# A change to a kernel

A Trainium2 kernel in Tile. Each change is traced through the code before it is run; then its result is given, and at the end why.

## The inputs

From the reference program:

~~~python
D_MODEL = 1024
BATCH = 1
SEQ = 1024
DEPTH = 1
CHUNK = 64
Q_BLOCK = 128
HEAD_DIM = 64
FOX_HEADS = 8
DSA_HEADS = 8
IDX_HEADS = 8
IDX_DIM = 32
TOPK_MAX = 256
ROPE_THETA = 500000.0
ROPE_FRACTION = 4
D_FF = 2816
N_SUBLAYERS = 3
NORM_EPS = 1e-6
FOX_WIDTH = FOX_HEADS * HEAD_DIM
DSA_WIDTH = DSA_HEADS * HEAD_DIM
IN_SIZES = (FOX_WIDTH, FOX_WIDTH, FOX_WIDTH, FOX_HEADS, DSA_WIDTH, HEAD_DIM, HEAD_DIM, IDX_HEADS * IDX_DIM, IDX_DIM, IDX_HEADS, D_MODEL, D_MODEL)
D_IN = sum(IN_SIZES)
kernel_name = 'hybrid_fox_dsa_macaron_block'
_drawn_inputs = setup_inputs
def setup_inputs(seed: int = 0) -> dict:
    key = jax.random.key(seed)
    ks = jax.random.split(key, 24)
    L = DEPTH
    def nrm(k, shape, fan_in, gain=1.0):
        return jax.random.normal(k, shape, jnp.float32) * (gain * fan_in ** -0.5)
    x = jax.random.normal(ks[0], (BATCH, SEQ, D_MODEL), jnp.float32)
    c = jax.random.normal(ks[1], (BATCH, D_MODEL), jnp.float32)
    offsets = jax.random.randint(ks[2], (BATCH, 1), 0, 1024) * CHUNK
    positions = (offsets + jnp.arange(SEQ, dtype=jnp.int32)[None, :]).astype(jnp.int32)
    ada_w = nrm(ks[3], (L, D_MODEL, 3 * N_SUBLAYERS * D_MODEL), D_MODEL, 0.5)
    ada_b = 0.02 * jax.random.normal(ks[4], (L, 3 * N_SUBLAYERS * D_MODEL), jnp.float32)
    norm_g = 1.0 + 0.05 * jax.random.normal(ks[5], (L, N_SUBLAYERS, D_MODEL), jnp.float32)
    ffn1_w1 = nrm(ks[6], (L, D_MODEL, D_FF), D_MODEL)
    ffn1_w3 = nrm(ks[7], (L, D_MODEL, D_FF), D_MODEL)
    ffn1_w2 = nrm(ks[8], (L, D_FF, D_MODEL), D_FF)
    w_in = nrm(ks[9], (L, D_MODEL, D_IN), D_MODEL)
    fox_f_bias = 2.0 + 0.1 * jax.random.normal(ks[10], (L, FOX_HEADS), jnp.float32)
    fox_qk_g = 1.0 + 0.05 * jax.random.normal(ks[11], (L, 2, HEAD_DIM), jnp.float32)
    dsa_qk_g = 1.0 + 0.05 * jax.random.normal(ks[12], (L, 2, HEAD_DIM), jnp.float32)
    w_br_fox = nrm(ks[13], (L, FOX_WIDTH, D_MODEL), FOX_WIDTH)
    w_br_dsa = nrm(ks[14], (L, DSA_WIDTH, D_MODEL), DSA_WIDTH)
    w_out = nrm(ks[15], (L, D_MODEL, D_MODEL), D_MODEL)
    ffn2_w1 = nrm(ks[16], (L, D_MODEL, D_FF), D_MODEL)
    ffn2_w3 = nrm(ks[17], (L, D_MODEL, D_FF), D_MODEL)
    ffn2_w2 = nrm(ks[18], (L, D_FF, D_MODEL), D_FF)
    return {'x': x, 'c': c, 'positions': positions, 'ada_w': ada_w, 'ada_b': ada_b,
            'norm_g': norm_g, 'ffn1_w1': ffn1_w1, 'ffn1_w3': ffn1_w3, 'ffn1_w2': ffn1_w2,
            'w_in': w_in, 'fox_f_bias': fox_f_bias, 'fox_qk_g': fox_qk_g, 'dsa_qk_g': dsa_qk_g,
            'w_br_fox': w_br_fox, 'w_br_dsa': w_br_dsa, 'w_out': w_out,
            'ffn2_w1': ffn2_w1, 'ffn2_w3': ffn2_w3, 'ffn2_w2': ffn2_w2}
def setup_inputs(seed=0):
    import zlib
    import numpy as np
    out = dict(_drawn_inputs(seed))
    spreads = {}
    factors = {'ada_b': 3.705, 'norm_g': 4.454, 'fox_f_bias': 64.0, 'fox_qk_g': 8.0, 'dsa_qk_g': 8.0}
    for name, (base, spread) in spreads.items():
        noise = np.random.default_rng([zlib.crc32(name.encode()), seed]).standard_normal(out[name].shape)
        drawn = base * np.exp(spread * noise) if base else spread * noise
        out[name] = jnp.asarray(drawn.astype(out[name].dtype))
    for name, factor in factors.items():
        out[name] = (out[name] * factor).astype(out[name].dtype)
    return out
~~~

## The kernel

This version passes the check below. Parts that the changes do not touch are left out, as marked.

~~~python
from contextlib import ExitStack
import numpy as np
import concourse.bass as bass
import concourse.tile as tile
from concourse import mybir
F32 = mybir.dt.float32
F32R = mybir.dt.float32r
BF16 = mybir.dt.bfloat16
U32 = mybir.dt.uint32
I32 = mybir.dt.int32
U16 = mybir.dt.uint16
AF = mybir.ActivationFunctionType
# ... lines 13 to 17 left out
T = 1024
FF = 2816
NF = FF // 128
H = 512
EPS = 1e-6
BIG = 1e30
# ... lines 24 to 31 left out
def split(k, hi, lo, src, act=True):
# ... lines 33 to 48 left out
    for _ in range(3):
# ... lines 50 to 52 left out
class SquareSum:
    def __init__(self, k, eng=None):
        self.k, self.acc, self.eng = k, None, eng or k.nc.gpsimd
    def add(self, x):
        nc = self.k.nc
        sq = t512(self.k, name="nsq" if self.acc else "nacc")
        nc.scalar.activation(sq, x, AF.Square)
        if self.acc:
            self.eng.tensor_add(self.acc, self.acc, sq)
        else:
            self.acc = sq
def norm_rms(k, acc, tmp, ptile):
    nc = k.nc
    ps = ptile()
    for b in range(4):
        nc.tensor.matmul(ps[:, b:b + 1], acc[:, b * 128:b * 128 + 128], k.ones_col, start=True, stop=True)
    return norm_root(k, ps[:, 0:4], tmp)
# ... lines 70 to 75 left out
def norm_spread(k, r, ptile):
    rb = ptile()
    for b in range(4):
        k.nc.tensor.matmul(rb[:, b * 128:b * 128 + 128], r[:, b:b + 1].to_broadcast([128, 128]), k.ident,
                           start=True, stop=True)
    return rb
def norm_apply(k, s, hf, x, rb, cs=range(8)):
    nc = k.nc
    if cs[0] == 0:
        k.hh[hf], k.hl[hf] = [], []
    u = {}
    def scaled(c):
        u[c] = t512(k, name="nt")
        nc.vector.tensor_mul(u[c], x[c][hf], rb)
    scaled(cs[0])
    for c in cs:
        if c + 1 in cs:
            scaled(c + 1)
        t = u[c]
        nc.scalar.activation(t, t, AF.Identity, scale=k.A[:, s * 8 + c:s * 8 + c + 1],
                             bias=k.mod[:, 3 * s * 8 + c:3 * s * 8 + c + 1])
        a, b = k.h_tile(hf), k.h_tile(hf)
        split(k, a, b, t)
        k.hh[hf].append(a)
        k.hl[hf].append(b)
class Ring:
    def __init__(self, *pools):
        self.split = [(p, n) for p, n, _ in pools for _ in range(n)]
        self.raws = [(p, n) for p, _, n in pools for _ in range(n)]
        self.i = self.j = 0
    def raw(self):
        p, n = self.raws[self.j % len(self.raws)]
        self.j += 1
        return p.tile([128, D], F32, tag="wr", name="wr", bufs=n)
    def pair(self):
        p, n = self.split[self.i % len(self.split)]
        self.i += 1
        return tuple(p.tile([128, D], F32R, tag=t, name=t, bufs=n) for t in ("wh", "wl"))
def load_w(k, src, n):
    nc = k.nc
    raw = k.w.raw()
    nc.sync.dma_start(raw[:, :n], src)
    hi, lo = k.w.pair()
    nc.scalar.activation(hi[:, :n], raw[:, :n], AF.Copy)
    k.lo_eng.tensor_sub(lo[:, :n], raw[:, :n], hi[:, :n].bitcast(F32))
    return hi, lo
def t512(k, dt=F32, name="t", home="c"):
    p, tag, n = k.homes[home]
    return p.tile([128, H], dt, tag=tag, name=name, bufs=n)
class Halves:
    def __init__(self, k, pool, halves, engines):
        self.k, self.pool, self.halves, self.engines, self.n = k, pool, halves, engines, 0
    def split(self, src):
        nc = self.k.nc
        hi, lo = (self.pool.tile([128, H], F32R, tag=t, name=t, bufs=self.halves) for t in ("wh", "wl"))
        nc.scalar.activation(hi, src, AF.Copy)
        self.engines[self.n % len(self.engines)].tensor_sub(lo, src, hi.bitcast(F32))
        self.n += 1
        return hi, lo
    def raw(self, src, i, home="c", name="wr"):
        t = t512(self.k, name=name, home=home)
        self.k.nc.sync.dma_start(t, src[:, i * H:i * H + H])
        return t
def part4(w, c):
    s = slice(c % 4 * 128, c % 4 * 128 + 128)
    return w[c // 4][0][:, s], w[c // 4][1][:, s]
def proj_t(k, ps, w, hf):
    hi, lo = w
    for c in range(8):
        cs = slice(c * 128, c * 128 + 128)
# ... lines 146 to 152 stand in the diff
        hi, lo = w[c // 2] if len(w) == 4 else w[c]
        j = c % 2 * n if len(w) == 4 else 0
        cs = slice(j, j + n)
        mm3(k, ps, k.hh[hf][c][:, o:o + 128], k.hl[hf][c][:, o:o + 128], hi[:, cs], lo[:, cs], c == 0, c == 7)
# ... lines 157 to 164 left out
def rope_tables(k, pos_i, room, inv_t):
# ... lines 166 to 169 left out
    nc.vector.tensor_copy(pf, pos_i)
# ... lines 171 to 177 left out
    for rnd, step in enumerate((4096.0, 1.0, 1.0)):
# ... lines 179 to 213 left out
NA = 432
# ... lines 215 to 219 left out
    nc.vector.tensor_reduce(v, sq, axis=AX.X, op=ALU.add)
# ... lines 221 to 230 left out
def small_parts(k, p, tmp, ps_t):
# ... lines 232 to 234 left out
    sq = tmp.tile([128, T], F32, tag="ir", name="dksq", bufs=2)[:, 0:512]
# ... lines 236 to 288 left out
    for h0 in (0, 2, 4, 6):
# ... lines 290 to 320 left out
def topk(k, tmp):
# ... lines 322 to 328 left out
    for qb in qbs:
# ... lines 330 to 333 left out
        lo, hi = s16[:, :, 0], s16[:, :, 1]
        hs[qb], ls[qb] = (tmp.tile([128, n], U16, name=f"tk{x}{qb}") for x in "hl")
        a = tmp.tile([128, T], U16, tag="tka", name="tka", bufs=1)[:, :n]
        nc.vector.tensor_scalar(a, hi, 32768.0, 65535.0, op0=ALU.is_ge, op1=ALU.mult)
# ... lines 338 to 391 left out
        nc.vector.tensor_scalar(y, s, t, BIG, op0=ALU.is_lt, op1=ALU.mult)
# ... lines 393 to 398 left out
def group(k, src, n, ptile, wide, done, weight=1.9):
# ... lines 400 to 409 left out
    for i in range(4):
        hi, lo = next(src)
        for tk in range(8):
# ... lines 413 to 415 left out
            for c in range(2):
                hh, hl = (t[hf][2 * i + c][:, o:o + 128] for t in (k.hh, k.hl))
                cs = slice(c * n, c * n + n)
# ... lines 419 to 424 left out
def squares(k, tmp, v, t, tk):
    sq = tmp.tile([128, 512], F32, tag="fsq", name="fsq", bufs=1)
# ... lines 427 to 429 left out
def fox_group(k, p, tmp, src, pr, ptile, wide=False):
# ... lines 431 to 433 left out
    def done(tk, ps):
        nc.scalar.activation(t[:, tk, :], ps[:, :384], AF.Copy)
        if tk % 2:
            later(k, 1, lambda: squares(k, tmp, v, t, tk))
# ... lines 438 to 441 left out
def dq_group(k, p, tmp, src, g, ptile, weight):
# ... lines 443 to 445 left out
    def done(tk, ps):
        nc.scalar.activation(t[:, tk, :], ps[:, :256], AF.Copy)
        if tk % 2:
            later(k, 1, lambda: squares(k, tmp, v, t, tk))
# ... lines 450 to 466 left out
class Ahead:
    def __init__(self, k, parts, n):
        self.k, self.parts, self.q, self.n = k, list(parts), [], n
        self.fill(n)
    def fill(self, n):
# ... lines 472 to 500 left out
def q_stacks(k, src, gain, ps_t):
    nc = k.nc
    out = [k.ap0.tile([128, T], F32R, tag="qs", name="qs", bufs=4) for _ in range(2)]
    for hf in range(2):
# ... lines 505 to 508 left out
        for h in range(2):
            own, oth = slice(h * 64, h * 64 + 64), slice(64 - h * 64, 128 - h * 64)
            hi, lo = out[h][own, sl], out[h][oth, sl]
# ... lines 512 to 545 left out
def att_scores(k, p, hd, j, ps2):
    nc = k.nc
    pr = []
    for qb in (2 * j, 2 * j + 1):
# ... lines 550 to 553 left out
        for i in range(n):
            o = ps[:, i * 512:i * 512 + m]
            last = hd.diag and i == n - 1
# ... lines 557 to 570 left out
def att_values(k, p, hd, j, pr, ps_t, ps_y):
    nc = k.nc
    py = ps_y()
# ... lines 574 to 583 left out
    last = None
    for g in range(j + 1):
        pt = ps_t(F32)
        if g == j:
            hi, lo = k.pz[k.pz_i % len(k.pz)]
            k.pz_i += 1
            pairs, sl = ((1, 1, 1), (2, 0, 0), (3, 0, 1)), slice(128, 512)
        else:
            hi = p.tile([128, H], F32R, tag="pth", name="pth", bufs=3)
            lo = p.tile([128, H], F32R, tag="ptl", name="ptl", bufs=3)
            pairs, sl = ((0, 0, 0), (1, 0, 1), (2, 1, 0), (3, 1, 1)), slice(0, 512)
# ... lines 595 to 602 left out
        last = (g, hi, lo)
# ... lines 604 to 655 left out
        for hi, hd in enumerate(heads):
# ... lines 657 to 664 left out
        for _ in prep:
            pass
    yield from att_values(k, p, *pend, ps_t, ps_y)
class ModHalf:
    def __init__(self, k, i, h, bank):
        self.k, self.i, self.h, self.bank, self.raws, self.n = k, i, h, bank, [], 0
# ... lines 671 to 676 left out
    def add(self, n=1):
        k, nc = self.k, self.k.nc
        for kc in range(self.n, self.n + n):
            c = k.cond[:, kc:kc + 1]
            if kc == 0:
                self.acc = t512(k, name="macc")
                nc.vector.tensor_scalar(self.acc, self.raws[0], c, None, op0=ALU.mult)
            else:
                nc.vector.scalar_tensor_tensor(self.acc, self.raws[kc], c, self.acc, op0=ALU.mult, op1=ALU.add)
        self.n += n
    def columns(self):
        t = self.bank()
        for b in range(4):
            self.k.nc.tensor.matmul(t[:, b:b + 1], self.acc[:, b * 128:b * 128 + 128], self.k.ones_col, start=True, stop=True)
        mod_done(self.k, self.i, t, 4 * self.h, 4)
# ... lines 692 to 704 left out
    def steps(self, d_row):
        k, nc = self.k, self.k.nc
        for n in range(8):
            self.load(n + 2)
            self.add()
            yield
        hi, lo = (t512(k, F32R, "mh") for _ in range(2))
        split(k, hi, lo, self.acc)
        for _ in range(10):
            yield
        t = self.bank()
        for j, m in enumerate((hi, lo)):
            nc.tensor.matmul(t[0:1, :], k.ones_r, m, start=j == 0, stop=j == 1)
        r = t512(k, name="mrow")
        nc.scalar.activation(r[0:1, :], t[0:1, :], AF.Copy)
        yield
        d = d_row[self.i][self.h]
        nc.sync.dma_start(d, r[0:1, :])
        yield
        cols = k.c.tile([128, 4], F32, tag="mcol", name="mcol", bufs=2)
        nc.sync.dma_start(cols, d.rearrange("o (b p) -> p (o b)", p=128))
        yield
        mod_done(k, self.i, cols, 4 * self.h, 4)
def side_by_side(gens):
    gens, on, n = list(gens), [], 0
    while gens or on:
        if gens and n % 8 == 0:
            on.append(gens.pop(0))
        for g in list(on):
            if next(g, on) is on:
                on.remove(g)
        n += 1
        yield
# ... lines 738 to 747 left out
PAIRS = NF // 2
class Operands:
    def __init__(self, k, s, x):
        self.k, self.s, self.x, self.rb = k, s, x, [None, None]
        k.B = {n: [] for n in ("b11", "b21", "b22", "t1", "t2", "t3", "t4")}
# ... lines 753 to 755 left out
    def pair(self, name, src, shift=None, home="c"):
# ... lines 757 to 763 left out
        k.B[name].append((a, b))
    def scale(self, c, hf):
        t, i = self.x[c][hf], self.s * 8 + c
        self.k.nc.vector.scalar_tensor_tensor(t, t, self.k.A[:, i:i + 1], self.rb[hf], op0=ALU.mult, op1=ALU.mult)
    def block(self, c):
        self.scale(c, 0)
        self.pair("b11" if c < 4 else "b21", self.x[c][0], self.shift(c), "h0")
    def first(self):
        for c0 in (0, 4):
            for c in range(4):
                self.block(c0 + c)
            yield
    def second(self):
# ... lines 777 to 779 left out
        nc.vector.tensor_sub(d, k.mod[:, i + 4:i + 8], k.mod[:, i:i + 4])
        t2, t3 = [], []
        def sums(c):
            t3.append(t512(k, name="t3"))
            t2.append(t512(k, name="t2"))
            nc.vector.tensor_sub(t3[c], x[c + 4][1], x[c][1])
            nc.vector.tensor_add(t2[c], x[c][0], t3[c])
            self.pair("t2", t2[c], self.shift(c + 4), "h1")
# ... lines 788 to 797 stand in the diff
            nc.vector.tensor_sub(x[c + 4][0], x[c + 4][0], t2[c])
        yield
        for c in range(4):
            nc.vector.tensor_sub(x[c][1], x[c][1], x[c][0])
# ... lines 802 to 804 left out
            self.pair("t4", x[c + 4][0])
        yield
        for c in range(4):
            self.pair("b22", x[c + 4][1], self.shift(c + 4))
# ... lines 809 to 819 stand in the diff
                (self.a11, self.a12)[h][m] = self.wq.raw(self.w13[self.i, :, m], h, home)
    def load2(self):
        for m in range(2):
            self.a21[m], self.a22[m] = (self.wq.raw(self.w13[self.i + PAIRS, :, m], h) for h in range(2))
    def sum32(self, eng):
        sub = eng.tensor_sub
        for m in range(2):
            sub(self.a21[m], self.a11[m], self.a21[m])
            self.s2[m] = t512(self.k, name="s2")
            sub(self.s2[m], self.a22[m], self.a21[m])
    def sum14(self, eng):
        for m in range(2):
            eng.tensor_add(self.a11[m], self.a11[m], self.s2[m])
# ... lines 833 to 838 stand in the diff
        s = slice(c * 128, c * 128 + 128)
        mm3(self.k, ps, w[0][:, s], w[1][:, s], *self.k.B[b][c], c == 0, c == 3)
    def product(self, src, b):
        if self.opened:
            return self.opened.pop(0)
        w, ps = self.weight(src), self.bank()
        for c in range(4):
            self.block(ps, w, b, c)
        return ps
    def tile(self):
        return t512(self.k, name="z")
    def store(self, n, t):
# ... lines 851 to 856 stand in the diff
            nc.vector.tensor_add(out, ps, t)
            return out
        def result(m, j, t):
            if m == 0:
# ... lines 861 to 867 stand in the diff
        for m in range(2):
            u[m] = tile()
            nc.scalar.activation(u[m], product(self.a11[m], "b11"), AF.Copy)
            yield
        for m in range(2):
            result(m, "b11", plus(tile(), product(self.a12[m], "b21"), u[m]))
            yield
        for m in range(2):
            plus(u[m], product(self.s2[m], "t2"), u[m])
            yield
        for m in range(2):
            v[m] = plus(tile(), product(self.a21[m], "t3"), u[m])
            yield
        for m in range(2):
            ps = product(self.a11[m], "t1")
# ... lines 883 to 885 left out
        for m in range(2):
            result(m, "b21", plus(v[m], product(self.a22[m], "t4"), v[m]))
            yield
        for m in range(2):
            result(m, "b12", plus(u[m], product(self.a12[m], "b22"), u[m]))
            if m == 1:
# ... lines 892 to 894 left out
                nc.vector.tensor_sub(g["b12"], g["b12"], g["b11"])
                store("t1", g["b12"])
                t2 = tile()
                nc.vector.tensor_add(t2, g["b11"], t)
# ... lines 899 to 903 left out
def up_all(k, pairs, head, order, steps, ahead, extra, again=False):
    nc = k.nc
    order = order + [(i, n) for i in range(head) for n in range(4, 14)] + [(i, n) for i in range(head, PAIRS) for n in range(14)]
    def stores(last):
        while k.stores and (last or k.stores[0][0] <= k.up_step):
            _, d, t = k.stores.pop(0)
# ... lines 910 to 933 stand in the diff
class Down:
    ORDER = (("a11", "b11", None), ("a12", "b21", "s3"), ("s2", "t2", "s2"), ("a11", "t3", "s1"), ("a22", "t4", "s4"),
             ("a21", "t1", None), ("a12", "b22", None))
    LEAD = 6
    def __init__(self, k, s, w2, wq, bank, d_g, homes, x_in, done):
        self.k, self.s, self.w2, self.wq, self.bank, self.d_g, self.done = k, s, w2, wq, bank, d_g, done
        self.a = {n: [None] * PAIRS for n in ("a11", "a12", "a21", "a22", "s2")}
# ... lines 941 to 947 stand in the diff
    def loads(self, upto):
        while self.loaded < min(upto, 7 * PAIRS):
            p, q = divmod(self.loaded, PAIRS)
            for n in (("a11",), ("a12", "a21"), ("a22",), (), (), (), ())[p]:
                self.load_a(n, q)
            t = self.g[p, q] = t512(self.k, name="g")
            self.k.nc.sync.dma_start(t, self.d_g[q, OPERANDS.index(self.ORDER[p][1])])
            for n, m in {0: [(q - 5, 0)] if q >= 5 else [], 2: [(q, 1)], 3: [(4 + q, 1), (4 + q, 0)]}.get(p, []):
                if n < (4 if p < 3 else 8):
                    t = self.x[n][m] = t512(self.k, name="xc")
                    self.x_in(t, n, m)
            self.loaded += 1
    def sum(self, n, q):
        a, nc = {m: t[q] for m, t in self.a.items()}, self.k.nc
        if n == "s3":
            nc.vector.tensor_sub(a["a11"], a["a11"], a["a21"])
        elif n == "s2":
            t = self.a["s2"][q] = t512(self.k, name="s2")
            nc.vector.tensor_sub(t, a["a22"], a["a11"])
        elif n == "s1":
            nc.vector.tensor_add(a["a21"], a["a21"], a["a22"])
        elif n == "s4":
            nc.vector.tensor_sub(a["a12"], a["a12"], a["s2"])
    def add(self, i, j, d, ps):
# ... lines 972 to 979 stand in the diff
            add(0, 0, d, u[d])
        elif p == 1:
            add(0, 0, d, ps)
            done(self.x[d][0], d, 0)
# ... lines 984 to 990 left out
        elif p == 4:
            add(1, 0, d, ps)
            done(self.x[4 + d][0], 4 + d, 0)
        elif p == 5:
            add(0, 1, d, ps)
            add(1, 1, d, ps)
            done(self.x[4 + d][1], 4 + d, 1)
        else:
            add(0, 1, d, ps)
            done(self.x[d][1], d, 1)
    def run(self, steps={}):
        k = self.k
        for p, (first, _, early) in enumerate(self.ORDER):
            ps = [self.bank() for _ in range(4)]
            ops = []
            def mms(d, q):
                w, m = ops[q]
                c = slice(d * 128, d * 128 + 128)
                mm3(k, ps[d], w[0][:, c], w[1][:, c], *m, q == 0, q == PAIRS - 1)
            together = PAIRS - 3 if p == 6 else PAIRS
# ... lines 1011 to 1016 stand in the diff
                w = self.wq.split(self.a[first][q])
                ops.append((w, self.wq.split(self.g.pop((p, q)))))
                if early not in (None, "s2"):
                    self.sum(early, q)
                if q < together:
                    for d in range(4):
                        mms(d, q)
            for d in range(4):
# ... lines 1025 to 1030 stand in the diff
    for br in range(2):
        for pr in range(4):
            a = p.tile([128, T], F32R, tag="yw", name="yh", bufs=16)
            b = p.tile([128, T], F32R, tag="yw", name="yl", bufs=16)
            for hf in range(2):
                sl = slice(hf * H, hf * H + H)
# ... lines 1037 to 1039 left out
            y.append((a, b))
    m = [[None] * 8, [None] * 8]
    for d0 in range(0, 8, 2):
        raws = [[k.wq.raw(wbr[d0 + i], j, "g") for j in range(2)] for i in range(2)]
        w = [[k.wq.split(t) for t in r] for r in raws]
        ps = {}
        for br in range(2):
            for i in range(2):
                for hf in range(2):
                    ps[br, i, hf] = q = pt1()
                    for kb in range(4):
                        sl = slice(hf * H, hf * H + H)
# ... lines 1052 to 1088 left out
    at = [0] * len(gens)
# ... lines 1090 to 1094 left out
    for g, _ in gens:
        for _ in g:
            pass
def beside(gen, n, main, total):
    done, sum_ = 0, 0.0
# ... lines 1100 to 1104 left out
    for _ in gen:
# ... lines 1106 to 1111 left out
    for _ in gen:
# ... lines 1113 to 1115 left out
        with tc.high_priority(offset=1500):
# ... lines 1117 to 1121 left out
def chain(*gens):
    for g in gens:
        yield from g
def layer(tc, xT, c, pos, ada_w, ada_b, ng, inv, w13a, w2a, w_a, w_f, w_q, w_g, fb, fg, dg, wbr, wout, w13b, w2b, out):
    with ExitStack() as es:
        k = K()
        k.nc = nc = tc.nc
        def pool(stack, name, **kw):
            if kw.get("space") != DRAM:
                kw["reuse_waits"] = "tile"
            return stack.enter_context(tc.tile_pool(name=name, bufs=1, **kw))
# ... lines 1133 to 1150 left out
        k.ident = cst([128, 128], F32, "ident")
        k.ident_r = cst([128, 128], F32R, "ident_r")
        k.ident_b = cst([128, 128], BF16, "ident_b")
        k.causal_b = cst([128, 128], BF16, "causal_b")
        k.mod = cst([128, 72], F32, "mod")
# ... lines 1156 to 1162 left out
        d_x = dram([8, 128, T], "d_x")
        d_row = [[dram([1, H], f"d_row{i}{h}") for h in range(2)] for i in range(9)]
        k.d_na = dram([8, 128, NA], "d_na")
        k.d_dkv = dram([128, 8, 128], "d_dkv")
        k.d_f = dram([8, T], "d_f")
        k.d_qkv = [dram([128, 8, 384], f"d_qkv{i}") for i in range(4)]
        k.d_dq = [dram([128, 8, 128], f"d_dq{i}") for i in range(4)]
        k.d_gate = dram([16, 128, T], "d_gate")
        k.d_y = [[dram([128, T], f"d_y{b}{i}") for i in range(4)] for b in range(2)]
# ... lines 1172 to 1180 stand in the diff
            bank = lambda: pp.tile([128, H], F32, tag="b", name="b", bufs=8)
            x = [[t512(k, name="x") for _ in range(2)] for _ in range(8)]
            rms = [None, None]
# ... lines 1184 to 1190 stand in the diff
            def opened(c):
# ... lines 1192 to 1197 stand in the diff
                k.ada_b = const_in([128, 72], "ada_b", ada_b)
                k.ng = const_in([128, 24], "ng", ng)
                on = t512(k, name="on")[:, 0:128]
                nc.gpsimd.memset(on, 1.0)
                nc.gpsimd.affine_select(k.ident, on, pattern=[[-1, 128]], compare_op=ALU.is_equal, fill=0.0, base=0,
                                        channel_multiplier=1)
                for n in range(8):
                    mod[1, 0].load(n + 1)
                    mod[0, 0].load(n + 1)
                for i in range(4):
                    pairs[i].load1("c", (0,))
                sq = SquareSum(k, nc.vector)
                for i in range(8):
                    sq.add(x[i][0])
                wq.engines = [nc.gpsimd]
                ps = bank()
                for b in range(4):
                    nc.tensor.matmul(ps[:, b:b + 1], sq.acc[:, b * 128:b * 128 + 128], k.ones_col, start=True, stop=True)
                mod[1, 0].add(2)
                rms[0] = norm_root(k, ps[:, 0:4], rp)
                mod[1, 0].add(6)
                ops.rb[0] = norm_spread(k, rms[0], bank)
# ... lines 1220 to 1226 stand in the diff
                    p.opened = [bank() for _ in range(2)]
# ... lines 1228 to 1263 stand in the diff
                g2 = const_in([128, 2], "g2", fg)
# ... lines 1265 to 1334 stand in the diff
                nc.sync.dma_start(k.d_na[tk], t[:, :NA])
            def first(tk):
                ps = bank()
                proj_n(k, ps[:, :NA], wa, NA, tk)
# ... lines 1339 to 1342 left out
            stats(1)
            first(3)
            rb = norm_spread(k, rms[1], bank)
            ps = [bank() for _ in range(4)]
            for c in range(8):
                norm_apply(k, 1, 1, down.x, rb, [c])
                for b in range(4):
                    o = slice(b * 128, b * 128 + 128)
                    mm3(k, ps[b][:, :NA], k.hh[1][c][:, o], k.hl[1][c][:, o], *wa[c], c == 0, c == 7)
# ... lines 1352 to 1358 stand in the diff
        k.mask = {qb: sp.tile([128, (qb + 1) * 128], BF16, name=f"mk{qb}") for qb in range(2)}
        for qb in range(2):
            nc.gpsimd.memset(k.mask[qb], 0.0)
            nc.gpsimd.memset(k.mask[qb][0:64, qb * 128 + 64:qb * 128 + 128], BIG)
        k.thr = sp.tile([128, 6], F32, name="thr")
        with ExitStack() as ph:
            fp = pool(ph, "fox")
            ip = pool(ph, "idx")
            pp = pool(ph, "ps2", space=PSUM)
            pj = lambda: pp.tile([128, H], F32, tag="pj", name="pj", bufs=2)
            pt = lambda dt: pp.tile([128, H], dt, tag="pt", name="pt", bufs=2)
            p2 = lambda: pp.tile([128, T], F32, tag="p2", name="p2", bufs=2)
            k.na = ip.tile([128, 8, NA], F32, name="na")
# ... lines 1372 to 1374 left out
            g0 = chain(fox_group(k, fp, fp, w_f[0], 0, pj), fox_group(k, fp, fp, w_f[1], 1, pj))
            weave((index_scores(k, ip, ip, pt, p2), 9), (g0, 18))
            while k.tails:
                tick(k)
        k.ap0 = pool(s3, "att0")
        with ExitStack() as ph:
            fp = pool(ph, "fox2")
            tp = pool(ph, "topk")
            pq = pool(ph, "ps2b", space=PSUM)
            pj = lambda: pq.tile([128, H], F32, tag="pj", name="pj", bufs=8)
# ... lines 1385 to 1400 left out
            py = lambda: pp.tile([128, H], F32, tag="py", name="py", bufs=2)
# ... lines 1402 to 1420 left out
        bank = lambda: pp.tile([128, H], F32, tag="b", name="b", bufs=8)
        with ExitStack() as ph:
# ... lines 1423 to 1427 left out
            rp = pool(ph, "rms", side="right")
# ... lines 1429 to 1433 left out
            sq, rms = [SquareSum(k), SquareSum(k)], [None, None]
            ops = Operands(k, 2, x)
            pairs = [UpPair(k, i, w13b, wq, bank, d_g[1]) for i in range(PAIRS)]
            def load_x(j):
# ... lines 1438 to 1442 left out
            def squares(hf):
                for i in range(8):
                    sq[hf].add(x[i][hf])
            def stats(hf):
                rms[hf] = norm_rms(k, sq[hf].acc, rp, bank)
            def spread(hf):
                ops.rb[hf] = norm_spread(k, rms[hf], bank)
            def of_dve():
                wq.engines = [nc.vector]
            halves = [ops.first(), ops.second()]
            more = lambda hf: next(halves[hf], None)
            rest = side_by_side(ModHalf(k, 7, h, bank).steps(d_row) for h in range(2))
            steps = {
                0: [lambda: load_x(0)], 3: [lambda: load_x(1)], 8: [lambda: squares(0)], 9: [lambda: stats(0)],
                10: [lambda: keep(0), lambda: spread(0)],
                11: [lambda: more(0), pairs[0].load1], 12: [lambda: more(0), pairs[0].load2],
                13: [pairs[1].load1, lambda: pairs[0].sum32(nc.gpsimd)], 14: [pairs[2].load1, of_dve]}
            for n in range(9):
                steps.setdefault(n, []).append(lambda: [next(rest, None) for _ in range(4)])
            mixer_out(k, m, x, wout, bank, steps)
# ... lines 1463 to 1477 stand in the diff
def _nat(w):
    n = w.shape[1]
    return np.ascontiguousarray(w.reshape(4, 2, 128, n).transpose(0, 2, 1, 3).reshape(4, 128, 2 * n))
def _cols(w):
    n = w.shape[0] // 128
    return np.ascontiguousarray(w.reshape(n, 128, -1, 128).transpose(2, 1, 0, 3).reshape(-1, 128, n * 128))
def layout(x, c, positions, ada_w, ada_b, norm_g, ffn1_w1, ffn1_w3, ffn1_w2, w_in, fox_f_bias, fox_qk_g, dsa_qk_g,
# ... lines 1485 to 1489 left out
    return {
# ... lines 1491 to 1497 left out
        "w13a": _up(ffn1_w1[0], ffn1_w3[0]),
        "w2a": con(ffn1_w2[0].reshape(NF, 128, D)),
        "w_a": _nat(np.concatenate([iq, ik, dk, dv, iw, ff], 1)),
# ... lines 1501 to 1511 left out
def kernel(**inputs):
# ... lines 1513 to 1516 left out
    for name, a in layout(**{n: np.asarray(v) for n, v in inputs.items()}).items():
        arrays[f"in_{name}"] = a
        args.append(nc.dram_tensor(f"in_{name}", a.shape, mybir.dt.from_np(a.dtype), kind="ExternalInput").ap())
    args.append(nc.dram_tensor("out_dram", (8, 128, T), F32, kind="ExternalOutput").ap())
# ... lines 1521 to 1525 left out
~~~

## The check

Each version is built for the chip and then run in the instruction-level simulator with its race detector on. The run must end, and the outputs must be finite and agree with the reference within bounds. A version can fail by a data race, a semaphore race, a deadlock, NaN or inf, wrong values, a read of memory that it has not written, or a refusal by the build. The simulator fills memory that was never written with NaN and refuses most reads of bytes that still belong to an earlier tile. Tile gives a tile its slot at its first write; tiles of one tag take their slots in the order in which the code first writes them, while other ready work may be reordered; a deadlock over slots is found when the kernel is built.

## Change 1, to the kernel above

~~~diff
--- before.py
+++ after.py
@@ -146,7 +146,8 @@
         mm3(k, ps, hi[:, cs], lo[:, cs], k.hh[hf][c], k.hl[hf][c], c == 0, c == 7)
         yield
 def load_group(k, src, n):
-    return [load_w(k, src[i], 2 * n) for i in range(4)]
+    w, k.early = k.early, []
+    return w + [load_w(k, src[i], 2 * n) for i in range(len(w), 4)]
 def proj_n(k, ps, w, n, tk):
     hf, o = tk // 4, (tk % 4) * 128
     for c in range(8):
@@ -788,10 +789,8 @@
         for c in range(4):
             self.scale(c, 1)
             self.scale(c + 4, 1)
-            if c:
-                sums(c - 1)
-        sums(3)
-        yield
+            sums(c)
+            yield
         for c in range(4):
             self.pair("t3", t3[c], d[:, c:c + 1], "h1")
         for c in range(4):
@@ -809,11 +808,11 @@
         yield
 OPERANDS = ("b11", "b21", "b22", "t1", "t2", "t3", "t4")
 class UpPair:
-    def __init__(self, k, i, w13, wq, bank, d_g):
-        self.k, self.i, self.w13, self.wq, self.bank, self.d_g = k, i, w13, wq, bank, d_g
+    def __init__(self, k, i, w13, wq, bank, d_g, early=False):
+        self.k, self.i, self.w13, self.wq, self.bank, self.d_g, self.early = k, i, w13, wq, bank, d_g, early
         self.a11, self.a21, self.a12, self.a22, self.s2 = ([None, None] for _ in range(5))
         self.run = self.steps()
-        self.ahead, self.opened = [], []
+        self.ahead, self.opened, self.taken = [], [], 0
     def load1(self, home="g", halves=(0, 1)):
         for m in range(2):
             for h in halves:
@@ -833,6 +832,11 @@
             eng.tensor_sub(self.a12[m], self.a12[m], self.s2[m])
     def split_ahead(self, *srcs):
         self.ahead += [self.wq.split(t) for t in srcs]
+    def split_more(self, upto):
+        srcs = [t for w in (self.s2, self.a21, self.a11, self.a22, self.a12) for t in w]
+        while len(self.ahead) < upto and self.taken < 10:
+            self.split_ahead(srcs[self.taken])
+            self.taken += 1
     def weight(self, src):
         return self.ahead.pop(0) if self.ahead else self.wq.split(src)
     def block(self, ps, w, b, c):
@@ -851,6 +855,7 @@
         k = self.k
         k.stores.append((k.up_step + 4, self.d_g[self.i, OPERANDS.index(n)], t))
     def steps(self):
+        early = self.early
         nc, tile, product, store = self.k.nc, self.tile, self.product, self.store
         u, v, z, g = [None, None], [None, None], {}, {}
         def plus(out, ps, t):
@@ -861,7 +866,7 @@
                 z[j] = t
                 nc.scalar.activation(t, t, AF.Silu)
             else:
-                nc.vector.tensor_mul(t, t, z[j])
+                (nc.gpsimd if early and j == "b11" else nc.vector).tensor_mul(t, t, z[j])
                 g[j] = t
                 if j != "b12":
                     store(j, t)
@@ -910,24 +915,30 @@
             nc.sync.dma_start(d, t)
     for i, n in order:
         p = pairs[i]
-        if n == (8 if i < 2 else 4):
-            p.sum14(nc.vector if i < 2 else nc.gpsimd)
-        if n == 5 and i < PAIRS - 1 and (again or i >= head - 1):
+        by_hand = again and i == 0
+        if n == (8 if i < 2 and not by_hand else 4):
+            p.sum14(nc.vector if i < 2 and not by_hand else nc.gpsimd)
+        l1, l2, l3 = (8, 10, 12) if by_hand else (5, 9, 9)
+        if n == l1 and i < PAIRS - 1 and (again or i >= head - 1):
             pairs[i + 1].load1()
-        if n == 9 and i < PAIRS - 1:
+        if n == l2 and i < PAIRS - 1:
             pairs[i + 1].load2()
+        if n == l3 and i < PAIRS - 1:
             pairs[i + 1].sum32(nc.gpsimd)
         if (i, n) == (1, 4):
             p.wq.engines = [nc.vector, nc.gpsimd]
         if (i, n) == (PAIRS - 1, 8):
             ahead()
+        if by_hand:
+            p.split_more(3)
         next(p.run)
         k.up_step += 1
         stores(False)
         for f in steps.get(k.up_step, ()):
             f()
-        if i >= 2 and len(order) - k.up_step < (PAIRS - 2) * 14:
+        if i >= 2 and len(order) - k.up_step < (PAIRS - 2) * 14 and k.up_step % 8:
             next(extra, None)
+        yield
     for _ in extra:
         pass
     stores(True)
@@ -941,7 +952,7 @@
         self.g, self.u, self.loaded = {}, {}, 0
         self.homes = list(homes)
         self.x = [[None] * 2 for _ in range(8)]
-        self.x_in = x_in
+        self.x_in, self.late, self.step = x_in, [], 0
     def load_a(self, n, q):
         i, half = (q, n[0] == "a" and n[1] == "2") if n[2] == "1" else (q + PAIRS, n[1] == "2")
         self.a[n][q] = self.wq.raw(self.w2[i], int(half), self.homes.pop(0), "a")
@@ -972,8 +983,13 @@
         k, db = self.k, 4 * i + d
         t = self.x[db][j]
         k.nc.vector.scalar_tensor_tensor(t, ps, k.G[:, self.s * 8 + db:self.s * 8 + db + 1], t, op0=ALU.mult, op1=ALU.add)
+    def stores(self, last=False):
+        while self.late and (last or self.late[0][0] <= self.step):
+            self.late.pop(0)[1]()
     def out(self, p, d, ps):
-        u, add, done, nc = self.u, self.add, self.done, self.k.nc
+        u, add, nc = self.u, self.add, self.k.nc
+        def done(*a):
+            self.late.append((self.step + 5, self.done(*a)))
         if p == 0:
             u[d] = t512(self.k, name="u")
             nc.scalar.activation(u[d], ps, AF.Copy)
@@ -1011,6 +1027,8 @@
             for q in range(PAIRS):
                 for f in steps.get((p, q), ()):
                     f()
+                self.step += 1
+                self.stores()
                 self.loads(p * PAIRS + q + 1 + self.LEAD)
                 if early == "s2":
                     self.sum("s2", q)
@@ -1025,6 +1043,8 @@
                 for q in range(together, PAIRS):
                     mms(d, q)
                 self.out(p, d, ps[d])
+                if p == 6 and self.s == 2:
+                    self.stores(True)
 def branches(k, p, wbr, pt1):
     nc = k.nc
     y = []
@@ -1172,9 +1192,10 @@
         s1, s2 = ExitStack(), ExitStack()
         hp[0] = pool(s1, "h0", side="right")
         d_g = [dram([PAIRS, 7, 128, H], f"d_g{i}") for i in range(2)]
+        w0s = ExitStack()
         with ExitStack() as ph:
-            k.wq = wq = Halves(k, pool(ph, "w0", side="right"), 8, [nc.vector, nc.gpsimd])
-            rp = pool(ph, "rms0", side="right")
+            k.wq = wq = Halves(k, pool(w0s, "w0", side="right"), 8, [nc.vector, nc.gpsimd])
+            rp = k.c
             k.homes = {"h0": (hp[0], "h", 16), "h1": (hp[1], "h", 16), "c": (pool(ph, "common0"), "t", 52)}
             k.homes["g"] = k.homes["c"]
             pp = pool(ph, "ps1", space=PSUM)
@@ -1184,7 +1205,7 @@
             def load_x(t, i, j):
                 nc.sync.dma_start(t, xT[i, :, j * H:j * H + H])
             head = 5
-            pairs = [UpPair(k, i, w13a, wq, bank, d_g[0]) for i in range(PAIRS)]
+            pairs = [UpPair(k, i, w13a, wq, bank, d_g[0], i < head) for i in range(PAIRS)]
             ops = Operands(k, 0, x)
             mod = {(i, h): ModHalf(k, i, h, bank) for h in range(2) for i in range(2)}
             k.up_step, k.stores = 0, []
@@ -1192,6 +1213,43 @@
                 for p in pairs[:2]:
                     for m in range(2):
                         p.block(p.opened[m], p.first_w[m], "b11", c)
+            def consts():
+                yield
+                nc.vector.tensor_copy(k.ident_r, k.ident)
+                nc.vector.tensor_copy(k.ident_b, k.ident)
+                cm = t512(k, name="cm")[:, 0:128]
+                nc.gpsimd.memset(cm, 0.0)
+                nc.gpsimd.affine_select(cm, cm, pattern=[[-1, 128]], compare_op=ALU.is_ge, fill=BIG, base=0,
+                                        channel_multiplier=1)
+                nc.vector.tensor_copy(k.causal_b, cm)
+                yield
+                nc.vector.tensor_scalar(k.g_dq, k.g_dq, -0.125, None, op0=ALU.mult)
+                k.g_fk = g2[:, 1:2]
+                nc.vector.tensor_scalar(g2[:, 0:1], g2[:, 0:1], -0.125, None, op0=ALU.mult)
+                k.g_fq = g2[:, 0:1]
+                yield
+                rope_tables(k, pos_i, t512(k, name="rt"), it)
+                yield
+            sq1 = [SquareSum(k), SquareSum(k)]
+            wa = []
+            def done(t, i, j):
+                sq1[j].add(t)
+                return lambda: nc.sync.dma_start(d_x[i, :, j * H:j * H + H], t)
+            def stats(j):
+                rms[j] = norm_rms(k, sq1[j].acc, rp, bank)
+            def h0(cs):
+                if cs[0] == 0:
+                    rms[0] = norm_spread(k, rms[0], bank)
+                norm_apply(k, 1, 0, down.x, rms[0], cs)
+            def load_wa(c):
+                t = t512(k, name="war")[:, 0:NA]
+                nc.sync.dma_start(t, w_a[c // 2][:, c % 2 * NA:c % 2 * NA + NA])
+                hi, lo = (t512(k, F32R, "wa")[:, 0:NA] for _ in range(2))
+                nc.scalar.activation(hi, t, AF.Copy)
+                nc.gpsimd.tensor_sub(lo, t, hi.bitcast(F32))
+                wa.append((hi, lo))
+            down = Down(k, 0, w2a, wq, bank, d_g[0], ["h0"] * 11 + ["h1"] * 16 + ["c"] * 6 + ["h0"] * 5 + ["c"] * 6, load_x, done)
+            rest = side_by_side(ModHalf(k, i, h, bank).steps(d_row) for i in range(2, 7) for h in range(2))
             with tc.manual_schedule():
                 for i in range(8):
                     load_x(x[i][0], i, 0)
@@ -1220,7 +1278,7 @@
                 row = mod[0, 0].row()
                 mod[1, 0].columns()
                 mod[0, 0].columns_of_row(row)
-                for i in range(2):
+                for i in range(3):
                     pairs[i].split_ahead(*pairs[i].a11)
                 for p in pairs[:2]:
                     p.first_w = [p.weight(None) for _ in range(2)]
@@ -1228,36 +1286,57 @@
                 for c in range(4):
                     ops.block(c)
                     opened(c)
-                for i in range(2, 4):
-                    pairs[i].split_ahead(*pairs[i].a11)
+                pairs[3].split_ahead(*pairs[3].a11)
                 run = lambda i: [next(pairs[i].run) for _ in range(2)]
                 step = lambda i: next(pairs[i].run)
-                run(0)
-                run(1)
                 for n in range(8):
                     mod[1, 1].load(n + 1)
                     mod[0, 1].load(n + 1)
                     mod[1, 1].add()
                     mod[0, 1].add()
-                    if n == 5:
-                        pairs[4].load1("c", (0,))
-                for i in range(2):
-                    pairs[i].load1("c", (1,))
+                pairs[4].load1("c", (0,))
                 for i in range(8):
                     load_x(x[i][1], i, 1)
-                for i in range(2, 5):
+                for i in range(head):
                     pairs[i].load1("c", (1,))
+                pairs[0].load1()
+                pairs[0].load2()
+                run(0)
+                run(1)
+                pairs[4].split_ahead(*pairs[4].a11)
                 run(2)
-                run(3)
-                pairs[4].split_ahead(*pairs[4].a11)
-                for i in range(2):
-                    pairs[i].split_ahead(*pairs[i].a12)
+                pairs[0].split_ahead(*pairs[0].a12)
+                sq = SquareSum(k)
+                for i in range(8):
+                    sq.add(x[i][1])
+                    if i == 3:
+                        step(3)
+                        mod[1, 1].columns()
+                        mod[0, 1].columns()
+                        for c in range(4, 6):
+                            ops.block(c)
+                        step(3)
+                        for c in range(6, 8):
+                            ops.block(c)
+                pairs[1].split_ahead(*pairs[1].a12)
                 step(4)
-                mod[1, 1].columns()
-                mod[0, 1].columns()
+                rms[1] = norm_rms(k, sq.acc, rp, bank)
                 step(4)
-                for c in range(4, 8):
-                    ops.block(c)
+                step(0)
+                ops.rb[1] = norm_spread(k, rms[1], bank)
+                second = ops.second()
+                more = lambda: next(second, None)
+                pairs[2].split_ahead(*pairs[2].a12)
+                step(0)
+                pairs[0].sum32(nc.gpsimd)
+                for i in range(1, head):
+                    more()
+                    step(i)
+                    if i + 2 < head:
+                        pairs[i + 2].split_ahead(*pairs[i + 2].a12)
+                    step(i)
+                up = up_all(k, pairs, head, [], {1: [more], 2: [more], 4: [more], 6: [more]}, lambda: down.loads(down.LEAD),
+                            chain(consts(), rest), True)
                 k.fbias = const_in([128, 8], "fbias", fb[None, :].to_broadcast([128, 8]))
                 k.g_dk = const_in([128, 64], "g_dk", dg[1:2, :].to_broadcast([128, 64]))
                 k.g_dq = const_in([128, 64], "g_dq", dg[0:1, :].to_broadcast([128, 64]))
@@ -1265,70 +1344,20 @@
                 it = const_in([128, 12], "inv", inv)
                 pos_i = k.c.tile([128, 8], I32, name="pos_i")
                 nc.sync.dma_start(pos_i, pos)
-                pairs[0].load1()
-                pairs[0].load2()
-                sq = SquareSum(k)
-                for i in range(8):
-                    sq.add(x[i][1])
-                    if i % 2 and i < 7:
-                        pairs[2 + i // 2].split_ahead(*pairs[2 + i // 2].a12)
-                run(0)
-                step(1)
-                rms[1] = norm_rms(k, sq.acc, rp, bank)
-                step(1)
-                step(2)
-                ops.rb[1] = norm_spread(k, rms[1], bank)
-                step(2)
-                second = ops.second()
-                next(second)
-                run(3)
-                pairs[0].sum32(nc.vector)
-                run(4)
-                wq.engines = [nc.vector, nc.gpsimd]
-            def consts():
-                yield
-                nc.vector.tensor_copy(k.ident_r, k.ident)
-                nc.vector.tensor_copy(k.ident_b, k.ident)
-                cm = t512(k, name="cm")[:, 0:128]
-                nc.gpsimd.memset(cm, 0.0)
-                nc.gpsimd.affine_select(cm, cm, pattern=[[-1, 128]], compare_op=ALU.is_ge, fill=BIG, base=0,
-                                        channel_multiplier=1)
-                nc.vector.tensor_copy(k.causal_b, cm)
-                yield
-                nc.vector.tensor_scalar(k.g_dq, k.g_dq, -0.125, None, op0=ALU.mult)
-                k.g_fk = g2[:, 1:2]
-                nc.vector.tensor_scalar(g2[:, 0:1], g2[:, 0:1], -0.125, None, op0=ALU.mult)
-                k.g_fq = g2[:, 0:1]
-                yield
-                rope_tables(k, pos_i, t512(k, name="rt"), it)
-                yield
-            sq = [SquareSum(k), SquareSum(k)]
-            wa = []
-            def done(t, i, j):
-                nc.sync.dma_start(d_x[i, :, j * H:j * H + H], t)
-                sq[j].add(t)
-            def stats(j):
-                rms[j] = norm_rms(k, sq[j].acc, rp, bank)
-            def h0(cs):
-                if cs[0] == 0:
-                    rms[0] = norm_spread(k, rms[0], bank)
-                norm_apply(k, 1, 0, down.x, rms[0], cs)
-            def load_wa(c):
-                t = t512(k, name="war")[:, 0:NA]
-                nc.sync.dma_start(t, w_a[c // 2][:, c % 2 * NA:c % 2 * NA + NA])
-                hi, lo = (t512(k, F32R, "wa")[:, 0:NA] for _ in range(2))
-                nc.scalar.activation(hi, t, AF.Copy)
-                nc.gpsimd.tensor_sub(lo, t, hi.bitcast(F32))
-                wa.append((hi, lo))
-            down = Down(k, 0, w2a, wq, bank, d_g[0], ["h0"] * 11 + ["h1"] * 16 + ["c"] * 6 + ["h0"] * 5 + ["c"] * 6, load_x, done)
-            rest = side_by_side(ModHalf(k, i, h, bank).steps(d_row) for i in range(2, 7) for h in range(2))
-            more = lambda: next(second, None)
-            up_all(k, pairs, head, [], {1: [more], 2: [more], 4: [more], 6: [more]},
-                   lambda: down.loads(down.LEAD), chain(consts(), rest), True)
+                for _ in range(10):
+                    next(up)
+            wq.engines = [nc.vector, nc.gpsimd]
+            for _ in up:
+                pass
             wq.engines = [nc.vector]
             steps = {(5, 4): [lambda: stats(0)], (5, 6): [lambda: h0(range(4))], (5, 8): [lambda: h0(range(4, 8))]}
             steps.update({(5, c): steps.get((5, c), []) + [lambda c=c: load_wa(c - 1)] for c in range(1, 9)})
             down.run(steps)
+            w0s.close()
+            w1 = pool(s1, "w1", side="right")
+            k.w = Ring((w1, 3, 1))
+            k.early = [load_w(k, w_f[0][i], 768) for i in range(3)]
+            down.stores(True)
             def natural(tk, ps):
                 t = t512(k, name="nat")
                 nc.scalar.activation(t[:, :NA], ps[:, :NA], AF.Copy)
@@ -1352,7 +1381,7 @@
             for b in range(4):
                 natural(4 + b, ps[b])
         w2 = pool(s2, "w2")
-        k.w = Ring((pool(s1, "w1", side="right"), 3, 1), (w2, 2, 2))
+        k.w = Ring((w1, 3, 1), (w2, 2, 2))
         s3 = ExitStack()
         sp = pool(s3, "s")
         k.s = {qb: sp.tile([128, (qb + 1) * 128], F32, name=f"s{qb}") for qb in range(2, 8)}
@@ -1463,15 +1492,18 @@
             keep(1)
             squares(1)
             next1 = lambda: more(1)
+            first1 = lambda: [more(1) for _ in range(4)]
             down = Down(k, 2, w2b, wq, bank, d_g[1], ["h0"] * 16 + ["h1"] * 16 + ["g"] * 12, lambda t, i, j: nc.sync.dma_start(t, d_x2[i, j]),
-                        lambda t, i, j: nc.sync.dma_start(out[i, :, j * H:j * H + H], t))
+                        lambda t, i, j: lambda: nc.sync.dma_start(out[i, :, j * H:j * H + H], t))
             last = side_by_side(ModHalf(k, 8, h, bank).steps(d_row) for h in range(2))
             k.up_step, k.stores = 0, []
-            up_all(k, pairs, 3, [(i, n) for i in range(3) for n in range(4)],
-                   {1: [lambda: stats(1)], 3: [lambda: spread(1)], 4: [next1], 12: [next1], 14: [next1], 16: [next1],
-                    18: [next1]}, lambda: down.loads(down.LEAD), chain(iter([None] * 20), last))
+            for _ in up_all(k, pairs, 3, [(i, n) for i in range(3) for n in range(4)],
+                   {1: [lambda: stats(1)], 3: [lambda: spread(1)], 4: [first1], 12: [next1], 14: [next1], 16: [next1],
+                    18: [next1]}, lambda: down.loads(down.LEAD), chain(iter([None] * 20), last)):
+                pass
             wq.engines = [nc.vector]
             down.run()
+            down.stores(True)
 def _up(w1, w3):
     w = np.stack([w1, w3]).reshape(2, 8, 128, NF, 128)
     return np.ascontiguousarray(w.transpose(3, 2, 0, 1, 4).reshape(NF, 128, 2, D))
~~~

### Trace

1. Hunks in order.
 - `load_group`: starts from `k.early`, loads indices `len(w)..3`.
 - `Operands.second`: four yields for the sums instead of one.
 - `UpPair`: `early`, `taken`, `split_more`; the `b11` multiply goes to gpsimd for early pairs.
 - `up_all`: becomes a generator; pair 0 gets its own points for `sum14`, `load1`, `load2`, `sum32`, and splits 3 ahead.
 - `Down`: `done` returns a closure for the store, queued in `late` by `step`.
 - `layer`: pool `w0` goes on its own stack `w0s`; `rp = k.c`; closures move up; the head is rescheduled.
 - After `down.run(steps)`: `w0s.close()`, pool `w1` opened early, `k.w = Ring((w1, 3, 1))`, three early `load_w` of `w_f[0]`; later `k.w = Ring((w1, 3, 1), (w2, 2, 2))`.
 - Second feed-forward: `first1`, the drained generator, closure stores.

2. `second`. Does each caller still advance far enough? In the first layer half, `more()` runs for i = 1..4, giving four sums, then up steps 1, 2, 4 and 6 call `more`. Before it was one `next` and the same four. In the second, `first1` calls `more(1)` four times at step 4, where one call stood. Sum c needs `x[c]` and `x[c+4]`, scaled in the two lines just above it. Closed.

3. Split slots of `w0` (8 of each tag) in the hand-ordered head. Pairs 0, 1, 2 and 3 split `a11`: 2+2+2+2 = 8, full. The split of pair 4's `a11` takes pair 0's slots, after `run(0)`. Pair 0's `a12` takes pair 1's, after `run(1)`. Pair 1's `a12` takes pair 2's, after `run(2)`. Pair 2's takes pair 3's, after both `step(3)`. Pair 3's is written in the loop at i=1, into pair 4's slots, after both `step(4)`. Pair 4's, at i=2, takes pair 0's `a12` slots, after both `step(0)`. Every reader is issued before the evicting writer. Closed.

4. `pairs[0].load1()` now comes before `run(0)`. Does the reload disturb a read? Pair 0's `a11` was already split into `first_w`, and `a12` is split from the new tile with the same data. The tile from `load1("c", (1,))` for pair 0 is left with no reader, which holds nothing beyond its DMA. Closed.

5. `split_more(3)` for pair 0. The order is `s2, a21, a11, a22, a12`, two each; `steps` asks for s2/t2, a21/t3, a11/t1, a22/t4, a12/b22, the same order. At n=4 `sum14` runs first on gpsimd, so `a11` and `a12` are in final form before they can be split; the old `a12` was used at n=2, 3. `taken` stops at 10. Pair 1's loads follow at n=8, 10 and its `sum32` at 12, before its own n=4. Closed.

6. The gpsimd multiply for `b11`: operands `t` and `z[j]` come from `tile()`, which is SBUF; no PSUM operand. In that respect it is legal: the Trainium skill (PSUM page) forbids GpSimd PSUM.

7. Names in closures. `consts` reads `g2`, `it`, `pos_i`; the first `next(extra)` needs `i >= 2`, and the ten hand-made `next(up)` all lie in pair 0 (n = 4..13). `g2`, `it` and `pos_i` are assigned before those. `k.early` is set before the printed `fox_group` calls. Closed.

8. `Down.late`. Could a store be lost or read altered data? The queue is flushed by `down.stores(True)` after both runs, and by the `p == 6 and self.s == 2` line. The `done` calls are on the last add to each tile, and `norm_apply` only reads `x`. Closed.

9. Space for `w1` where `w0` stood. `w0`: 2 tags × 8 × 2 KiB = 32 KiB. `w1`: 2 tags × 3 × 4 KiB + one raw of 4 KiB = 28 KiB (D = 1024). It fits on the right side above `h0`. Closed.

10. The ring itself. The early loads: `k.w = Ring((w1, 3, 1))`, three calls of `pair()`, so early[0], early[1], early[2] take all three `wh` and all three `wl` slots of `w1`. Their readers are the matmuls of fox group 0.
 Then `k.w = Ring((w1, 3, 1), (w2, 2, 2))` sets `self.i = self.j = 0`, with `split` = [w1, w1, w1, w2, w2]. The cursor begins at `w1` again, not at `w2`.

11. Question: which slot does the fourth weight of `w_f[0]` take? `load_group` returns `w + [load_w(k, src[i], 2 * n) for i in range(len(w), 4)]`, so i = 3 only. The raw goes to `raws[0]`, `w1`'s single raw slot, free once early[2] is split. `pair()` gives `split[0]` = `w1`, bufs 3. That is the fourth `wh` tile of a tag with three slots, so it needs the slot of early[0], or at best the first of the three to be released. No printed load lies between the new ring and this one: `index_scores` works from `k.na`, and its weights came through `load_wa`. Lines 1372-1374 are left out.

12. When is early[0] released? The body of non-wide `group` is partly left out (400-409), but the four-entry list fits `proj_n`, whose line `hi, lo = w[c // 2] if len(w) == 4 else w[c]` serves exactly it. `proj_n` does one token block: c = 0, 1 read w[0], c = 2, 3 w[1], c = 4, 5 w[2], c = 6, 7 w[3]. All eight token blocks use every weight, so early[0] is last read at tk = 7, c = 1; early[1] and early[2] later in tk = 7.

13. Can tk = 7 get there without w[3]? At tk = 0, c = 6 reads w[3], whose first write waits for a slot of early[0]. Token blocks take their PSUM from `pj`, bufs = 2: tk = 2 needs the bank of tk = 0, released only after c = 7 and its `done` copy. So reordering reaches at most tk = 0 and tk = 1, c = 0..5. The cycle is: w[3]'s split waits for early[0]'s release; that waits for tk = 7; that waits for tk = 0 to finish; that waits for w[3].
 Had group 0 walked the weights outermost over eight banks, early[0] would be free after its own pass; but `pj` here has two buffers, and `wide=False` is the default passed.

14. Check against the old code: four loads took w1, w1, w1, w2, leaving one `w2` slot for the next group's first weight. No tag held more live tiles than slots, so the cycle is new, caused by the three early tiles plus the restarted cursor.

15. Weighing. Steps 2-9 close. Steps 10-13 give a slot cycle independent of schedule, resting on the `proj_n` form of the non-wide group, whose call lines are unprinted. Slot cycles are found while the kernel is built, before any value is compared. The forecast is a deadlock at the fourth weight of the first fox group.

Verdict before the run: it deadlocks (chance of passing: 8 in 100).

### Result

The version deadlocked.

~~~text
DeadlockException: Deadlock detected!
Tile wr_7531 (needed by I-7532, InstDMACopy from kernel.py::117) is waiting for a slot of tag 'wr' (without tag= or offset=, a tile's tag is its name) of pool 'w1' (bufs=1); all of that tag's slots are held by wr_7101.
Tile wh_7103 (needed by I-7105, InstActivation from kernel.py::119) is waiting for a slot of tag 'wh' (without tag= or offset=, a tile's tag is its name) of pool 'w1' (bufs=3); all of that tag's slots are held by wh_6583, wh_6589, wh_6595.
Tile pj_7207 (needed by I-7208, InstMatmult from kernel.py::41) is waiting for a slot of tag 'pj' (without tag= or offset=, a tile's tag is its name) of pool 'ps2' (bufs=2); all of that tag's slots are held by pj_7107, pj_7133.
Tile wr_7537 (needed by I-7538, InstDMACopy from kernel.py::117) is waiting for a slot of tag 'wr' (without tag= or offset=, a tile's tag is its name) of pool 'w2' (bufs=2); all of that tag's slots are held by wr_7519, wr_7525.
If the tiles on a line above must be live at the same time, raise bufs= for their tag or give some of them another tag.
  line 1553, in kernel: with tile.TileContext(nc) as tc:
~~~

## Trying a fix

Steps 10 to 13 found it. `wh_7103` is the fourth weight's tile; `wh_6583`, `wh_6589` and `wh_6595` are the three early ones. `wr_7101` is its raw tile, and `pj_7107` and `pj_7133` the two open banks. The new ring's split cursor must start at `w2`.

~~~diff
--- before.py
+++ after.py
@@ -1383,4 +1383,5 @@
         w2 = pool(s2, "w2")
         k.w = Ring((w1, 3, 1), (w2, 2, 2))
+        k.w.i = 3
         s3 = ExitStack()
         sp = pool(s3, "s")
~~~

With the cursor at 3, the fourth weight takes a free `w2` pair and the next group goes on with `w2`, then `w1`, as before the change. The raw cursor may stay at 0, since `w1`'s single raw slot is free once early[2] is split. No space is added. The remaining risk is a value or slot fault in the second feed-forward, or in the rescheduled head, which the deadlock hid; the old rotation makes another ring cycle unlikely. Chance of passing: 83 in 100.

The patched version passed the check.

The run confirms that starting the split cursor at 3 removes the slot cycle, and the check passed; the patched version was not run on a chip. The patch cures the fault for the check. It adds no order and gives up no part of the change: the three early loads stay, and the fourth weight takes a `w2` pair, as before the change. No other printed place rebuilds a ring over live tiles.

## Why change 1 failed

A tag has `bufs` slots, and when all of them are held a new tile's first write waits until one is released; the build refuses the kernel when that release depends on the waiting tile. The rule comes from the check's description of Tile's slots. Before the change one ring served all four loads of the first fox group, so its own cursor led the fourth to `w2`.

On a chip. The build stops while the instructions are being ordered, so no program exists and nothing reaches a chip.

The trace in hindsight. Steps 10 to 13 decided it: the restarted cursor, the fourth tile on three slots, and the two `pj` banks that stop later token blocks. The patched version moves only the split cursor and passes, which bears out the restarted cursor.

Step 12 rested on left-out call lines, taking the non-wide group to use `proj_n`; the held `pj` banks fit that reading. Step 11 left lines 1372-1374 open; the message fits no load between.

No second fault showed. The patched version keeps the rest of the change, so its pass agrees, in the simulator, with the closings of steps 2 to 9, though no run tested those hunks one by one.

To carry over. When tiles are loaded early through one rotating allocator and a fresh one is then built over the same pool, check that its cursor continues after the live tiles. Otherwise count whether the next tile lands on a slot whose release depends on that same tile.
